# A change to a kernel

A Trainium2 kernel in raw Bass. Each change is traced through the code before it is run; then its result is given, and at the end why.

## The inputs

From the reference program:

~~~python
D_MODEL = 1024
BATCH = 1
SEQ = 1024
DEPTH = 1
DEC_BATCH = 1
DEC_SEQ = 512
PAST_LEN = 128
N_META = 16
GRID_W = 64
HEAD_DIM = 64
NA_HEADS = 8
NA_WIDTH = NA_HEADS * HEAD_DIM
NA_MAX_KH = 8
NA_KW = 16
DIFF_HEADS = 4
DIFF_WIDTH = DIFF_HEADS * 2 * HEAD_DIM
MIX_WIDTH = NA_WIDTH + DIFF_WIDTH
PROJ_WIDTH = 3 * NA_WIDTH + 3 * DIFF_WIDTH
Q_BLOCK = 128
ROPE_THETA = 10000.0
N_EXPERTS = 16
EC_CAPACITY_FACTOR = 2
D_FF_EXPERT = 2048
RMS_EPS = 1e-6
SUBLN_EPS = 1e-5
kernel_name = 'hymba_na_diffattn_ec_encoder'
_drawn_inputs = setup_inputs
def setup_inputs(seed: int = 0) -> dict:
    key = jax.random.key(seed)
    ks = jax.random.split(key, 20)
    f32 = jnp.float32
    nrm = lambda k, shape, s: jax.random.normal(k, shape, f32) * s
    return {
        'x_prompt': nrm(ks[0], (BATCH, SEQ, D_MODEL), 1.0),
        'x_sample': nrm(ks[1], (DEC_BATCH, DEC_SEQ, D_MODEL), 1.0),
        'meta_tokens': nrm(ks[2], (N_META, D_MODEL), 1.0),
        'norm_mix': 1.0 + nrm(ks[3], (DEPTH, D_MODEL), 0.01),
        'w_in': nrm(ks[4], (DEPTH, D_MODEL, PROJ_WIDTH), D_MODEL ** -0.5),
        'na_rpb': nrm(ks[5], (DEPTH, NA_HEADS, 2 * NA_MAX_KH - 1, 2 * NA_KW - 1), 0.02),
        'na_meta_bias': nrm(ks[6], (DEPTH, NA_HEADS, N_META), 0.02),
        'lambda_q1': nrm(ks[7], (DEPTH, HEAD_DIM), 0.1),
        'lambda_k1': nrm(ks[8], (DEPTH, HEAD_DIM), 0.1),
        'lambda_q2': nrm(ks[9], (DEPTH, HEAD_DIM), 0.1),
        'lambda_k2': nrm(ks[10], (DEPTH, HEAD_DIM), 0.1),
        'diff_subln': 1.0 + nrm(ks[11], (DEPTH, 2 * HEAD_DIM), 0.01),
        'w_out': nrm(ks[12], (DEPTH, MIX_WIDTH, D_MODEL), MIX_WIDTH ** -0.5),
        'norm_ffn': 1.0 + nrm(ks[13], (DEPTH, D_MODEL), 0.01),
        'w_router': nrm(ks[14], (DEPTH, D_MODEL, N_EXPERTS), D_MODEL ** -0.5),
        'w_gate': nrm(ks[15], (DEPTH, N_EXPERTS, D_MODEL, D_FF_EXPERT), D_MODEL ** -0.5),
        'w_up': nrm(ks[16], (DEPTH, N_EXPERTS, D_MODEL, D_FF_EXPERT), D_MODEL ** -0.5),
        'w_down': nrm(ks[17], (DEPTH, N_EXPERTS, D_FF_EXPERT, D_MODEL), D_FF_EXPERT ** -0.5),
        'final_norm': 1.0 + nrm(ks[18], (D_MODEL,), 0.01),
    }
def setup_inputs(seed=0):
    import zlib
    import numpy as np
    out = dict(_drawn_inputs(seed))
    spreads = {}
    factors = {'norm_mix': 4.65,
     'na_rpb': 8.0,
     'na_meta_bias': 8.0,
     'lambda_k1': 14.103,
     'lambda_q2': 5.126,
     'lambda_k2': 8.0,
     'diff_subln': 6.807,
     'norm_ffn': 4.663,
     'final_norm': 33.461,
     'lambda_q1': 4.076}
    for name, (base, spread) in spreads.items():
        noise = np.random.default_rng([zlib.crc32(name.encode()), seed]).standard_normal(out[name].shape)
        drawn = base * np.exp(spread * noise) if base else spread * noise
        out[name] = __import__('jax').numpy.asarray(drawn.astype(out[name].dtype))
    for name, factor in factors.items():
        out[name] = (out[name] * factor).astype(out[name].dtype)
    return out
~~~

## The kernel

This version passes the check below. Parts that the changes do not touch are left out, as marked.

~~~python
from contextlib import ExitStack
import numpy as np
import concourse.bass as bass
from concourse import mybir
f32 = mybir.dt.float32
f32r = mybir.dt.float32r
u32 = mybir.dt.uint32
ALU = mybir.AluOpType
ACT = mybir.ActivationFunctionType
AX = mybir.AxisListType
P = 128
D = 1024
KD = D // P
N_META = 16
GRID_W = 64
DH = 64
NA_HEADS = 8
N_PROMPT, N_SAMPLE = 1024, 512
N_REAL = N_PROMPT + N_SAMPLE
FULL = N_REAL // P
TAIL = 2 * N_META
NTOK = N_REAL + TAIL
NT = FULL + 1
# ... lines 24 to 26 left out
UNITS = 4
# ... lines 28 to 33 left out
KH, KW = 8, 16
MASKED = -1e30
RMS_EPS, SUB_EPS = 1e-6, 1e-5
LAMBDA_INIT = 0.2
QCOLS = ((0, 384), (384, 768), (768, 1152), (1152, NTOK))
QMAX = NTOK - 1152
FCH = 256
# ... lines 41 to 44 left out
NRAW, NW = 4, 6
MIXR = 4
LEAD = 4
WIN, QW, QR = 32, 16, 8
WSTART = (0, 8, 24, 32)
KROWS = (12, 12, 8)
KCOLS = tuple(n * WIN for n in KROWS)
SLOT = sum(KCOLS) + 3 * N_META
BOFF = (0, KCOLS[0] + N_META, KCOLS[0] + KCOLS[1] + 2 * N_META)
PADR = 8
BROWS = 16
VCH = 24
SLOT_DMAS = 2 * 5 + 3
CREDIT = 1
# ... lines 59 to 77 left out
        self.sem, self.base, self.n, self.total = sem, 0, 0, 0
# ... lines 79 to 92 left out
def build(nc, x_all, w_in, w_out, w_router, w_gate, w_up, w_down, rpb, meta_bias, lambdas, vecs,
          final_norm, rope, ident_in, flip_in, pair_mask, y):
    acc_d = nc.dram_tensor("residual_rows", (NTOK, D), f32, kind="Internal").ap()
    mix_d = nc.dram_tensor("mixed_heads", (NTOK, D), f32, kind="Internal").ap()
    h_d = nc.dram_tensor("normed_rows", (NTOK, D), f32, kind="Internal").ap()
    ROFF = 2 * KH - 1
    COFF = 2 * KW - 1
    FROWS = PADR + NA_HEADS * ROFF + PADR
    full_h = nc.dram_tensor("bias_full", (3, QW, FROWS, WIN), f32, kind="Internal")
    band_h = nc.dram_tensor("bias_band", (3, QW, NA_HEADS, BROWS, WIN), f32, kind="Internal")
    ctx = ExitStack()
    with ctx:
# ... lines 105 to 107 left out
        def at(name, shape, off, dt=f32):
            size = int(np.prod(shape[1:])) * 4
            assert start <= off and off + size <= limit, (name, off, size)
            spans.append((off, off + size, name))
            return nc.alloc_sbuf_tensor_at(name, list(shape), dt, offset=off)
        class Region:
            def __init__(self, off):
                self.off = off
            def __call__(self, name, shape, dt=f32):
                t = at(name, shape, self.off, dt)
                self.off += (int(np.prod(shape[1:])) * 4 + 31) // 32 * 32
                return t
        R = Region(start)
        ident = R("ident", [P, P])
        vec = R("vec", [P, 3 * KD])
# ... lines 123 to 131 left out
        rstd = R("rstd", [P, 2, 1])
# ... lines 133 to 137 left out
        pmask = R("pmask", [2 * N_META, P])
# ... lines 139 to 143 left out
        ms_d = R("ms_d", [P, NT, UNITS])
        rstd_d = R("rstd_d", [P, NT, UNITS])
        const_end = R.off
        R = Region(const_end)
        hT_hi = R("hT_hi", [P, KD, NTOK], f32r)
        hT_lo = R("hT_lo", [P, KD, NTOK], f32r)
        after_h = R.off
        wq_hi = R("wq_hi", [P, 3, KD, P], f32r)
        wq_off = R.off
# ... lines 153 to 175 stand in the diff
        e_df = R("e_df", [P, 2, 2, N_PROMPT + N_META])
# ... lines 177 to 187 stand in the diff
        wo_lo = R("wo_lo", [P, KD, D], f32r)
        w_rt = R("w_rt", [P, KD, N_EXP])
        assert R.off <= after_h
        R = Region(after_w)
# ... lines 192 to 198 left out
        R = Region(after_h)
# ... lines 200 to 215 left out
        R = Region(const_end)
# ... lines 217 to 229 left out
        R = Region(const_end)
# ... lines 231 to 234 left out
        ps = ctx.enter_context(nc.psum_tensor("ps", [P, 8 * 512], f32))
        BANK = 512
        def sem(name):
            return ctx.enter_context(nc.semaphore(name))
# ... lines 239 to 241 left out
        vm_ready = sem("vm_ready")
        lam_dot, lam_exp = sem("lam_dot"), sem("lam_exp")
        x_in = [sem(f"x_in{b}") for b in range(2)]
        ss_ready, ms_ready, rstd_ready = sem("ss_ready"), sem("ms_ready"), sem("rstd_ready")
        xn_ready, xT_ready, h_ready = sem("xn_ready"), sem("xT_ready"), sem("h_ready")
        h_scaled, h_hi_done = sem("h_scaled"), sem("h_hi_done")
        w_qkv_in, pj_ready = [sem(f"w_qkv_in{j}") for j in range(3)], sem("pj_ready")
        wq_hi_done, wq_lo_done = sem("wq_hi_done"), sem("wq_lo_done")
        pj_evac, vt_ready, v_evac = sem("pj_evac"), sem("vt_ready"), sem("v_evac")
        vw_in = [sem(f"vw_in{b}") for b in range(4)]
# ... lines 252 to 257 stand in the diff
        swp_in, qk_rot = sem("swp_in"), sem("qk_rot")
        df_ms, df_msn = sem("df_ms"), sem("df_msn")
        df_s, df_m, df_e, df_c = sem("df_s"), sem("df_m"), sem("df_e"), sem("df_c")
# ... lines 261 to 286 left out
        xf_in = [sem(f"xf_in{n}") for n in range(FULL // 2)]
# ... lines 288 to 301 left out
        CHUNKS = [(which, c) for which in range(3) for c in range(4)]
        NCH = len(CHUNKS)
# ... lines 304 to 315 left out
        def window(tile, f, kind, block):
            base = (4 * GRID_W, 0, N_PROMPT)[kind]
            rows = tile[f, base:base + KROWS[kind] * GRID_W].rearrange("p (r k) -> p r k", k=GRID_W)
            return rows[:, :, WSTART[block]:WSTART[block] + WIN]
        def queries(tile, f, kind, block):
            base = kind * QR * GRID_W + block * P
# ... lines 322 to 327 stand in the diff
            return (1 - a) * w
        def exps(a, w):
            mid = KCOLS[0] + N_META
            return (slice(mid - N_META - w, mid), slice(mid, mid + N_META + w))[a]
# ... lines 332 to 336 left out
        FILLS = [(h, n, min(P, np_ - n)) for h, np_ in ((full_h, 3 * QW * FROWS * WIN // 1024),
                                                        (band_h, 3 * QW * NA_HEADS * BROWS * WIN // 1024))
                 for n in range(0, np_, P)]
        DIAGS = 5
# ... lines 341 to 344 left out
        PAIRS = FULL // 2
# ... lines 346 to 351 left out
        def bcast(handle, off, dims):
            row = int(np.prod(handle.shape[1:]))
            return bass.AP(tensor=handle, offset=off, ap=[[row, handle.shape[0]]] + dims)
        @block.sync
        def _(sp):
            for b in range(2):
                for done in (xn2_out[b], y_out[b]):
                    sp.sem_inc(done, CREDIT)
# ... lines 360 to 385 stand in the diff
                              ap=[[FROWS * WIN + 1, n], [WIN, NA_HEADS * ROFF], [1, KW]])
                sp.dma_start(dst, src).then_inc(diag_in, 16)
            def edge(ct, c, n, k0):
                row0 = PADR - (n - 1)
                rows = NA_HEADS * ROFF + n - 1
                src = bass.AP(tensor=rpb.tensor, offset=row0 * COFF + KW - 1 - c, ap=[[COFF - 1, n], [COFF, rows], [1, KW]])
                dst = bass.AP(tensor=full_h, offset=((ct * QW + c) * FROWS + row0) * WIN + k0,
# ... lines 393 to 417 stand in the diff
                    for a in range(2):
                        h = 2 * u + a
                        first = PADR + h * ROFF if table is full_h else h * BROWS
                        src = bass.AP(tensor=table, offset=(ct * QW * rows + first + row0) * WIN,
                                      ap=[[WIN, nr], [rows * WIN, QW], [1, nrow * WIN]])
                        dst = bass.AP(tensor=bias, offset=(QW * r0 * 2 + b) * 2 * SLOT + a * (SLOT + N_META) + at_col,
                                      ap=[[4 * SLOT, nr * QW], [1, nrow * WIN]])
                        sp.dma_start(dst, src).then_inc(bias_in[b], 16)
# ... lines 426 to 434 left out
                for kind in range(3):
                    w = KCOLS[kind]
                    dst = bass.AP(tensor=bias, offset=b * 2 * SLOT + BOFF[kind] + w,
                                  ap=[[4 * SLOT, P], [SLOT - w, 2], [1, N_META]])
                    sp.dma_start(dst, meta_bias[2 * u:2 * u + 2, :].partition_broadcast(P)).then_inc(bias_in[b], 16)
            def swap_halves(u, c):
                g = ROPES * u + c
                sp.wait_ge(pj_evac, NCH * (UNITS + u) + c + 1)
                if g >= 1:
                    sp.wait_ge(qk_rot, g)
                src = (qTs, kTs)[c // 4][u % 2]
                c0, c1 = QCOLS[c % 4]
                cols = slice(c0, c1)
                for q in range(4):
                    o = q ^ 1
                    sp.dma_start(swp[32 * q:32 * q + 32, 0:c1 - c0], src[32 * o:32 * o + 32, cols]).then_inc(swp_in, 16)
            def load_windows(u, block):
                sp.wait_ge(v_evac, 4 * (u + 1) + CREDIT)
                if u > 0:
                    sp.wait_ge(na_o, NS * (u - 1) + max(s for s, x in enumerate(NA) if x[2] == block) + 1)
                for r in range(4):
                    p0 = (r % 2) * GRID_W + WSTART[block]
                    at_p = WIN * (3 - r)
                    sp.dma_start(v_na[at_p:at_p + WIN, block::4, :],
                                 v0[p0:p0 + WIN, r // 2:FULL:2, :]).then_inc(vw_in[block], 16)
            sp.wait_ge(band_in, 16)
            sp.wait_ge(bias_clear, 1)
            for i in range(2):
                load_bias(i)
            load_w(1, 0)
            for block in range(4):
# ... lines 466 to 471 stand in the diff
                        swap_halves(0, s - 1)
                    if s in (4, 8, 12):
                        load_w(u + 2, s // 4 - 1)
# ... lines 475 to 481 left out
                    if s >= 2:
# ... lines 483 to 486 left out
                        if kind is None:
                            sp.dma_start(mix_d[N_REAL:NTOK, u * P:u * P + P], mix[0:TAIL, g % MIXR, :]).then_inc(mix_out[g % MIXR], 16)
                        else:
                            dst = bass.AP(tensor=mix_d.tensor, offset=first_token(kind, block) * D + u * P,
                                          ap=[[GRID_W * D, QR], [D, QW], [1, P]])
                            sp.dma_start(dst, mix[:, g % MIXR, :]).then_inc(mix_out[g % MIXR], 16)
            for u in range(UNITS):
                if u == UNITS - 1:
                    sp.wait_ge(pj_ready, NCH * ITERS + CREDIT)
# ... lines 496 to 508 left out
            def c_loads(T):
# ... lines 510 to 515 left out
                sp.dma_start(xr[0:rows, b, :], x_all[row:row + rows, :]).then_inc(xr_in[b], 16)
# ... lines 517 to 533 left out
            with sp.Fori(0, N_EXP) as e:
                one = bass.ds(e, 1)
                for n in range(PIECES):
                    sp.wait_ge(lo_done, PIECES * e + n + 1)
                    if n < GU:
                        c = n // 2
                        src = (w_gate, w_up)[n % 2][one, :, c * FCH:(c + 1) * FCH].rearrange("o (k p) f -> p (o k) f", p=P)
                        dst = raw[:, n % NRAW, :].rearrange("p (k f) -> p k f", f=FCH)
                    else:
                        c = n - GU
                        src = w_down[one, :, c * P:(c + 1) * P].rearrange("o (m p) n -> p (o m) n", p=P)
                        dst = raw[:, n % NRAW, :].rearrange("p (m n) -> p m n", n=P)
                    sp.dma_start(dst, src).then_inc(raw_in[n % NRAW], 16)
# ... lines 547 to 551 left out
            with sp.Fori(0, PAIRS) as i:
                for b in range(2):
                    sp.wait_ge(y3, 2 * i + b + 1 + CREDIT)
                    sp.dma_start(y[bass.ds((2 * i + b) * P, P), :], yo[:, b, :]).then_inc(y_out[b], 16)
            for b in range(2):
                sp.wait_ge(y_out[b], 16 * PAIRS + CREDIT)
        @block.scalar
        def _(act):
            own = Chain(act_own)
            def copy(out, in_, scale=1.0):
                return act.activation(out, in_, ACT.Copy, scale=scale)
            for started in (df_sq, affT_evac):
# ... lines 564 to 598 stand in the diff
                if which == 2:
                    act.wait_ge(vt_ready, 4 * uu + c)
                    copy(vT[:, 0:c1 - c0], ps[:, off:off + c1 - c0]).then_inc(pj_evac, 1)
                elif which == 1 and uu < UNITS:
# ... lines 603 to 608 left out
                    ins.then_inc(pj_evac, 1)
                elif which == 1:
                    copy(kTs[uu % 2][:, c0:c1], ps[:, off:off + c1 - c0]).then_inc(pj_evac, 1)
                elif uu >= UNITS:
                    copy(qTs[uu % 2][:, c0:c1], ps[:, off:off + c1 - c0], DH ** -0.5).then_inc(pj_evac, 1)
                else:
                    for kind in range(3):
                        r0, r1 = max(6 * c, QR * kind), min(6 * c + 6, QR * (kind + 1))
                        if r0 < r1:
                            src = ps[:, off + (r0 - 6 * c) * GRID_W:off + (r1 - 6 * c) * GRID_W]
                            dst = qTs[uu % 2][:, kind * QR * GRID_W:(kind + 1) * QR * GRID_W]
                            dst = dst.rearrange("p (b r k) -> p r b k", b=4, r=QR)
                            ins = copy(dst[:, r0 - QR * kind:r1 - QR * kind, :, :],
                                       src.rearrange("p (r b k) -> p r b k", b=4, k=QW), DH ** -0.5)
# ... lines 623 to 640 stand in the diff
                        split_wq(u + 1, 2)
                    if s >= 1:
# ... lines 643 to 647 left out
                        if kind is not None:
                            w = KCOLS[kind]
                            copy(et_na[:, 0, 0:w], ps[:, 4 * BANK:4 * BANK + w]).then_inc(na_et_a, 1)
                    if s < NS:
                        ct, kind, block = NA[s]
                        rows, w = (TAIL, 0) if kind is None else (P, KCOLS[kind])
                        for a in range(2):
# ... lines 655 to 657 left out
                            act.activation(e_na[0:rows, exps(a, w)], e_na[0:rows, exps(a, w)], ACT.Exp,
                                           bias=nmax[0:rows, a, 0:1], scale=-1.0,
                                           accum_out=ssum[0:rows, s % 4, a:a + 1]).then_inc(na_e, 1)
            def split_wo(k):
                if k == 0:
                    act.wait_ge(w_out_in, 32)
                copy(wo_hi[:, k, :], w_out_sb[:, k, :]).then_inc(wo_hi_done, 1)
# ... lines 665 to 702 left out
            def mix_hi(T):
# ... lines 704 to 707 left out
                for h in range(2):
                    k0 = h * KD // 2
                    src = ps[:, h * BANK:(h + 1) * BANK].rearrange("p (k r) -> p k r", r=P)
                    copy(mixT_hi[:, b, k0:k0 + KD // 2, 0:rows], src[:, :, 0:rows],
                         vec[:, 2 * KD + k0:2 * KD + k0 + 1]).then_inc(mixT_hi_done, 1)
            def softmax_rows(T):
                b, rows, row = T % 2, c_rows(T), c_tile(T) * P
                act.wait_ge(lg_max, T + 1)
                act.activation(lg_e[0:rows, b, :], ps[0:rows, 6 * BANK:6 * BANK + N_EXP], ACT.Exp,
                               bias=nmax[0:rows, b, 0:1], accum_out=ssum[0:rows, b, 0:1]).then_inc(lg_exp, 1)
# ... lines 718 to 762 left out
            def result_rows(e, half):
                act.wait_ge(yt_ready, 2 * e + half + 1)
# ... lines 765 to 768 left out
            def expert(e, last):
                for m in range(NF):
# ... lines 771 to 773 left out
                    src = ps[:, 2 * (m % 2) * BANK:2 * (m % 2 + 1) * BANK].rearrange("p (j n) -> p j n", j=2)
                    copy(part[:, m % 2, :, :], src[:, :, SLOTS:2 * SLOTS]).then_inc(part_done, 1)
# ... lines 776 to 783 left out
                for d in range(KD):
# ... lines 785 to 794 left out
                    copy(y_part[:, d % 2, :], ps[:, off:off + SLOTS]).then_inc(ypart_done, 1)
                result_rows(e, 1)
            act.sem_inc(ye_a, 1)
            act.wait_ge(o_ready, NT)
# ... lines 799 to 810 left out
        def _(dve):
            own = Chain(dve_own)
            for started in (xn_ready, h_scaled, wq_lo_done, v_evac, na_sb, na_mix, df_et_d, df_mix, y3, sum_done,
                            yT_done):
                dve.sem_inc(started, CREDIT)
# ... lines 816 to 821 stand in the diff
                                         scale=1.0, scalar=0.0, op0=ALU.mult, op1=ALU.add,
                                         accum_out=lam_s[:, n:n + 1]).then_inc(lam_dot, 1)
            dve.wait_ge(lam_exp, 1)
            own.mark(dve.tensor_tensor(neglam[:, :], lam_e[:, 1:2], lam_e[:, 0:1], ALU.subtract))
# ... lines 826 to 873 stand in the diff
                if j == 0 and 0 < uu <= UNITS:
                    for block in range(4):
                        dve.wait_ge(vw_in[block], 64 * uu)
                src = ps[:, 5 * BANK:6 * BANK].rearrange("p (j n) -> p j n", n=P)
                ins = dve.tensor_copy(dst[:, 3 * j:3 * j + 3, :], src[:, 0:3, :])
                if j == 3:
                    ins = dve.tensor_copy(dst[0:TAIL, FULL, :], src[0:TAIL, 3, :])
# ... lines 881 to 886 stand in the diff
                parts = []
                for lo, hi, base in ((0, N_PROMPT, 0), (N_PROMPT, N_REAL, N_PROMPT)):
                    lo, hi = max(lo, c0), min(hi, c1)
                    if lo < hi:
                        parts.append((lo, hi, cos[:, lo - base:hi - base], sin[:, lo - base:hi - base]))
                if c1 == NTOK:
# ... lines 893 to 901 left out
                dve.tensor_tensor(dst[:, c0:c1], dst[:, c0:c1], swp[:, 0:c1 - c0], ALU.add).then_inc(qk_rot, 1)
            def na_mix_part(u, n):
# ... lines 904 to 910 left out
                    dve.wait_ge(mix_out[g % MIXR], 16 * (g // MIXR))
                dve.tensor_tensor(mix[0:rows, g % MIXR, :].rearrange("p (a d) -> p a d", a=2),
# ... lines 913 to 922 stand in the diff
                dve.tensor_tensor(v_meta[:, :], v0[0:TAIL, FULL, :], pmask[:, :], ALU.mult).then_inc(vm_ready, 1)
                for s in range(NS + 2):
                    n = s - 2 if u < UNITS - 1 else s - 10
                    if 0 <= n < 4:
                        evac_v(u + 1, n)
# ... lines 928 to 940 left out
                    if s < NS:
# ... lines 942 to 947 left out
                        rows, w, k = (TAIL, 0, 0) if kind is None else (P, KCOLS[kind], kind)
                        apart(dve)
                        for a in range(2):
                            c0 = a * SLOT + BOFF[k] + (KCOLS[0] if kind is None and a == 0 else 0)
                            dve.tensor_tensor_reduce(
                                out=e_na[0:rows, exps(a, w)], in0=ps[0:rows, a * BANK:a * BANK + w + N_META],
# ... lines 954 to 961 stand in the diff
                        split_wq(u + 1, 2)
                    if u == UNITS - 1 and 0 <= s - 2 < ROPES:
                        rotate(0, s - 2)
            def split_wo(k):
                dve.wait_ge(wo_hi_done, k + 1)
                dve.tensor_tensor(wo_lo[:, k, :], w_out_sb[:, k, :], wo_hi[:, k, :].bitcast(f32),
                                  ALU.subtract).then_inc(wo_lo_done, 1)
            for u in range(UNITS):
                last = u == UNITS - 1
                dve.wait_ge(df_ms, u + 1)
                for t0, nt, rows in ((0, FULL, P), (FULL, 1, TAIL)):
                    src = ps[0:rows, 0:2 * BANK].rearrange("p (c n) -> p c n", c=2)
# ... lines 974 to 983 left out
                for s in range(DS + 3 + last):
                    if not last and 0 <= s - 10 < 4:
                        evac_v(UNITS + u + 1, s - 10)
                    if 0 <= s - 1 < DS:
# ... lines 988 to 997 left out
                        dve.scalar_tensor_tensor(out=e_df[0:rows, b, 0, 0:w], in0=e_df[0:rows, b, 1, 0:w],
                                                 scalar=sr[0:rows, b, :], in1=e_df[0:rows, b, 0, 0:w],
                                                 op0=ALU.mult, op1=ALU.add).then_inc(df_c, 1)
# ... lines 1001 to 1059 left out
            def mix_lo(T):
                b, rows = T % 2, c_rows(T)
                for h in range(2):
                    dve.wait_ge(mixT_hi_done, 2 * T + h + 1)
                    k0 = h * KD // 2
                    src = ps[:, h * BANK:(h + 1) * BANK].rearrange("p (k r) -> p k r", r=P)
# ... lines 1066 to 1205 left out
            def expert(e, last):
                dve.wait_ge(ye_a, 2 * e + 1)
                dve.wait_ge(ye_d, 2 * e + 1)
                dve.tensor_copy(gate_cur[:, :].rearrange("p (h o) -> p h o", o=1),
                                gateT[:, :, bass.ds(e, 1)]).then_inc(gate_cp, 1)
                for m in range(NF):
                    i = NF * e + m
                    dve.wait_ge(part_done, i + 1)
                    src = ps[:, 2 * (m % 2) * BANK:2 * (m % 2 + 1) * BANK].rearrange("p (j n) -> p j n", j=2)
# ... lines 1215 to 1221 left out
                    dve.tensor_tensor(hf[:, m % 2, :], sil[:, m % 2, :], gusum[:, m % 2, 1, :],
                                      ALU.mult).then_inc(hf_done, 1)
# ... lines 1224 to 1247 left out
            with dve.Fori(0, PAIRS) as i:
                for b in range(2):
                    dve.wait_ge(rstd3, 2 * i + b + 1 + CREDIT)
                    dve.wait_ge(y_out[b], 16 * i + CREDIT)
                    dve.scalar_tensor_tensor(out=yo[:, b, :], in0=xf[:, bass.ds(2 * i + b, 1), :].rearrange("p o d -> p (o d)"),
                                             scalar=rstd[:, b, :], in1=g_fin[:, :], op0=ALU.mult,
                                             op1=ALU.mult).then_inc(y3, 1)
        @block.tensor
        def _(pe):
# ... lines 1257 to 1276 stand in the diff
                        pe.wait_ge(pj_evac, NCH * uu + n - banks + 1)
                off = bank * BANK
                for k in range(4 * half, 4 * half + 4):
                    for j, (wt, x) in enumerate(((wq_hi, hT_hi), (wq_hi, hT_lo), (wq_lo, hT_hi))):
                        ins = pe.matmul(ps[:, off:off + c1 - c0], wt[:, p, k, :], x[:, k, c0:c1],
                                        start=(k == 0 and j == 0), stop=(k == KD - 1 and j == 2))
# ... lines 1283 to 1289 stand in the diff
                for n in range(3):
                    ins = pe.transpose(ps[:, 5 * BANK + n * P:5 * BANK + n * P + P], vT[:, n * P:n * P + P], ident[:, :])
                if j == 3:
                    ins = pe.transpose(ps[0:TAIL, 5 * BANK + 3 * P:6 * BANK], vT[:, 3 * P:3 * P + TAIL], ident[:, :])
# ... lines 1294 to 1305 stand in the diff
                    ct, kind, block = NA[s]
                    pe.wait_ge(na_sb, 2 * (u * NS + s) + CREDIT)
                    if kind is None:
# ... lines 1309 to 1326 left out
                def transposed(n):
# ... lines 1328 to 1331 left out
                    if kind is None:
                        apart(pe)
                        pe.transpose(ps[0:2 * N_META, 3 * BANK:3 * BANK + TAIL], e_na[0:TAIL, both],
                                     ident[0:TAIL, 0:TAIL]).then_inc(na_t, 1)
# ... lines 1336 to 1342 left out
                    pe.transpose(ps[0:2 * N_META, 3 * BANK:3 * BANK + P], e_na[:, both], ident[:, :]).then_inc(na_t, 1)
# ... lines 1344 to 1381 left out
            for u in range(UNITS):
                last = u == UNITS - 1
                qT, kT = qTs[u % 2], kTs[u % 2]
# ... lines 1385 to 1670 left out
    rope = np.stack([np.concatenate([c, c, c, c]), np.concatenate([-s, s, -s, s])]).astype(np.float32)
# ... lines 1672 to 1700 left out
~~~

## The check

Each version is built for the chip and then run in the instruction-level simulator with its race detector on. The run must end, and the outputs must be finite and agree with the reference within bounds. A version can fail by a data race, a semaphore race, a deadlock, NaN or inf, wrong values, a read of memory that it has not written, or a refusal by the build. The simulator fills memory that was never written with NaN and refuses most reads of bytes that still belong to an earlier tile.

## Change 1, to the kernel above

~~~diff
--- before.py
+++ after.py
@@ -153,23 +153,30 @@
         wq_lo = R("wq_lo", [P, 3, KD, P], f32r)
         wqkv = at("wqkv", [P, 3, KD, P], wq_off)
         after_w = R.off
-        qTs = [R(f"qT{b}", [P, NTOK]) for b in range(2)]
+        qTs, kTs = [R("qT0", [P, NTOK])], []
         fill_off = R.off
-        kTs = [R(f"kT{b}", [P, NTOK]) for b in range(2)]
+        kTs += [R("kT0", [P, NTOK])]
+        late_off = R.off
+        qTs += [R("qT1", [P, NTOK])]
+        kTs += [R("kT1", [P, NTOK])]
         mix = R("mix", [P, MIXR, P])
+        after_mix = R.off
         vT = R("vT", [P, QMAX])
+        cos_off = R.off
         cos = R("cos", [P, N_PROMPT + N_META])
         sin = R("sin", [P, N_PROMPT + N_META])
+        after_sin = R.off
         swp = R("swp", [P, QMAX])
         kind_off = R.off
         v0 = R("v0", [P, NT, P])
         after_v0 = R.off
         v_na = R("v_na", [P, VCH, P])
         v_meta = R("v_meta", [2 * N_META, P])
-        bias = R("bias", [P, 2, 2 * SLOT])
         e_na = R("e_na", [P, 2 * (KCOLS[0] + N_META)])
         et_na = R("et_na", [P, 2, KCOLS[0]])
         et_meta = R("et_meta", [2 * N_META, P])
+        after_na = R.off
+        bias = R("bias", [P, 2, 2 * SLOT])
         mask_fill = at("mask_fill", [P, 1024], fill_off)
         R = Region(after_v0)
         vs = [v0, R("v1", [P, NT, P])]
@@ -177,11 +184,16 @@
         et_df = R("et_df", [P, 2, 9 * P])
         nsm = R("nsm", [P, 2, NT * N_META])
         nmm = R("nmm", [P, 2, NT])
-        R = Region(kind_off)
+        R = Region(after_v0)
         xt = R("xt", [P, 2, D])
         xn = R("xn", [P, 2, D])
+        assert R.off <= after_na
+        R = Region(late_off)
+        h_full = R("h_full", [P, 2, KD, P])
+        assert R.off <= after_mix
+        R = Region(cos_off)
         junk = R("junk", [P, 2, D])
-        h_full = at("h_full", [P, 2, KD, P], after_w)
+        assert R.off <= after_sin
         R = Region(const_end)
         w_out_sb = R("w_out_sb", [P, KD, D])
         wo_hi = R("wo_hi", [P, KD, D], f32r)
@@ -252,6 +264,7 @@
         mix_out = [sem(f"mix_out{b}") for b in range(MIXR)]
         fill_ready, fill_in, diag_in = sem("fill_ready"), sem("fill_in"), sem("diag_in")
         band_in, bias_clear, tables_in = sem("band_in"), sem("bias_clear"), sem("tables_in")
+        pmask_in = sem("pmask_in")
         mask_ready, bias_in = sem("mask_ready"), [sem(f"bias_in{b}") for b in range(2)]
         na_s, na_sb, na_e, na_t = sem("na_s"), sem("na_sb"), sem("na_e"), sem("na_t")
         na_et_a, na_et_d, na_o, na_mix = sem("na_et_a"), sem("na_et_d"), sem("na_o"), sem("na_mix")
@@ -322,6 +335,10 @@
             return tile[f, base:base + P]
         def order(uu):
             return (2, 0, 1) if uu < UNITS else (0, 1, 2)
+        def chunk_of(uu, n):
+            return (n % 3, n // 3) if uu == 0 else (n // 4, n % 4)
+        def x_rows(t):
+            return TAIL if t == FULL else P
         def main_at(a):
             return a * N_META
         def meta_at(a, w):
@@ -360,26 +377,33 @@
             sp.dma_start(ident[:, :], ident_in).then_inc(const_in, 16)
             sp.dma_start(vec[:, :], vecs).then_inc(const_in, 16)
             sp.dma_start(lam4[:, :, :], lambdas.partition_broadcast(P)).then_inc(const_in, 16)
-            def x_pair(i):
-                for b in range(2):
-                    sp.wait_ge(xn_ready, 2 * i + CREDIT)
-                    sp.dma_start(xt[:, b, :], x_all[(2 * i + b) * P:(2 * i + b + 1) * P, :]).then_inc(x_in[b], 16)
-            x_pair(0)
-            sp.dma_start(cos[:, :], rope[0]).then_inc(tables_in, 16)
-            sp.dma_start(sin[:, :], rope[1]).then_inc(tables_in, 16)
-            sp.dma_start(pmask[:, :], pair_mask).then_inc(tables_in, 16)
+            def load_x(t):
+                b, rows = t % 2, x_rows(t)
+                if t >= 2:
+                    sp.wait_ge(xn_ready, t - 1 + CREDIT)
+                sp.dma_start(xt[0:rows, b, :], x_all[t * P:t * P + rows, :]).then_inc(x_in[b], 16)
+            for t in range(2):
+                load_x(t)
             def load_w(uu, j):
-                if uu > 0:
+                if uu == 1:
+                    sp.wait_ge(pj_ready, NCH - 2 + j + CREDIT)
+                elif uu > 1:
                     sp.wait_ge(pj_ready, NCH * (uu - 1) + 4 * (j + 1) + CREDIT)
                 kind, u = uu // UNITS, uu % UNITS
                 col = (3 * kind + order(uu)[j]) * NA_W + u * P
                 sp.dma_start(wqkv[:, j, :, :], w_in_v[:, :, col:col + P]).then_inc(w_qkv_in[j], 16)
-            for j in range(3):
-                load_w(0, j)
+            load_w(0, 0)
+            sp.dma_start(pmask[:, :], pair_mask).then_inc(pmask_in, 16)
+            load_x(2)
+            load_w(0, 1)
+            load_x(3)
+            load_w(0, 2)
+            load_x(4)
             sp.wait_ge(fill_ready, 1)
             for h, n, rows in FILLS:
                 dst = bass.AP(tensor=h, offset=n * 1024, ap=[[1024, rows], [1, 1024]])
                 sp.dma_start(dst, mask_fill[0:rows, :]).then_inc(fill_in, 16)
+            load_x(5)
             def diagonal(ct, c, n, k0, off):
                 src = bass.AP(tensor=rpb.tensor, offset=PADR * COFF + off, ap=[[0, n], [COFF, NA_HEADS * ROFF], [1, KW]])
                 dst = bass.AP(tensor=full_h, offset=((ct * QW + c) * FROWS + PADR) * WIN + k0,
@@ -393,25 +417,25 @@
                               ap=[[(FROWS + 1) * WIN, n], [WIN, rows], [1, KW]])
                 sp.dma_start(dst, src).then_inc(diag_in, 16)
             half = KW // 2
-            for i in range(1, PAIRS):
-                x_pair(i)
-                if i == 2:
-                    sp.wait_ge(fill_in, 16 * len(FILLS))
-                    edge(0, 0, half, 0)
-                    diagonal(0, half, QW - half, 0, half - 1)
-                    diagonal(1, 0, QW, 0, half - 1)
-                if i == 3:
-                    diagonal(2, 0, half + 1, half, half - 1)
-                    edge(2, half + 1, QW - half - 1, KW)
-                if i == 5:
-                    sp.wait_ge(diag_in, 16 * DIAGS)
-                    src = bass.AP(tensor=full_h, offset=(PADR + 4) * WIN,
-                                  ap=[[FROWS * WIN, 3 * QW], [ROFF * WIN, NA_HEADS], [1, KH * WIN]])
-                    dst = bass.AP(tensor=band_h, offset=4 * WIN,
-                                  ap=[[NA_HEADS * BROWS * WIN, 3 * QW], [BROWS * WIN, NA_HEADS], [1, KH * WIN]])
-                    sp.dma_start(dst, src).then_inc(band_in, 16)
-            sp.wait_ge(xn_ready, 2 * PAIRS + CREDIT)
-            sp.dma_start(xt[0:TAIL, 0, :], x_all[N_REAL:NTOK, :]).then_inc(x_in[0], 16)
+            load_x(6)
+            sp.wait_ge(fill_in, 16 * len(FILLS))
+            edge(0, 0, half, 0)
+            diagonal(0, half, QW - half, 0, half - 1)
+            load_x(7)
+            diagonal(1, 0, QW, 0, half - 1)
+            load_x(8)
+            diagonal(2, 0, half + 1, half, half - 1)
+            edge(2, half + 1, QW - half - 1, KW)
+            load_x(9)
+            load_x(10)
+            sp.wait_ge(diag_in, 16 * DIAGS)
+            src = bass.AP(tensor=full_h, offset=(PADR + 4) * WIN,
+                          ap=[[FROWS * WIN, 3 * QW], [ROFF * WIN, NA_HEADS], [1, KH * WIN]])
+            dst = bass.AP(tensor=band_h, offset=4 * WIN,
+                          ap=[[NA_HEADS * BROWS * WIN, 3 * QW], [BROWS * WIN, NA_HEADS], [1, KH * WIN]])
+            sp.dma_start(dst, src).then_inc(band_in, 16)
+            load_x(11)
+            load_x(12)
             def load_bias(i):
                 u, ct, b = i // 3, i % 3, i % 2
                 def piece(table, rows, at_col, r0, nr, row0, nrow):
@@ -466,6 +490,8 @@
                 load_windows(0, block)
             for j in range(1, 3):
                 load_w(1, j)
+            sp.dma_start(cos[:, :], rope[0]).then_inc(tables_in, 16)
+            sp.dma_start(sin[:, :], rope[1]).then_inc(tables_in, 16)
             for u in range(UNITS):
                 for s in range(NS + 2):
                     if u == UNITS - 1 and 0 <= s - 1 < ROPES:
@@ -564,35 +590,25 @@
                 act.sem_inc(started, CREDIT)
             act.wait_ge(lam_dot, 2)
             act.activation(lam_e[:, :], lam_s[:, :], ACT.Exp).then_inc(lam_exp, 1)
-            def a_tile(b, count, rows):
-                act.wait_ge(x_in[b], count)
+            def squares(t):
+                b, rows = t % 2, x_rows(t)
+                if t >= 2:
+                    act.wait_ge(rstd_ready, t - 1 + CREDIT)
+                act.wait_ge(x_in[b], 16 * (t // 2) + 16)
                 act.activation(junk[0:rows, b, :], xt[0:rows, b, :], ACT.Square,
                                scale=D ** -0.5, accum_out=ms[0:rows, b, :]).then_inc(ss_ready, 1)
-            def a_squares(i):
-                for b in range(2):
-                    act.wait_ge(rstd_ready, 2 * i + CREDIT)
-                    a_tile(b, 16 * i + 16, P)
-            def h_parts(i, bs, rows):
-                for b in bs:
-                    act.wait_ge(h_scaled, 2 * i + b + 1 + CREDIT)
-                    copy(hT_hi[:, :, bass.ds((2 * i + b) * P, rows)], h_full[:, b, :, 0:rows]).then_inc(h_hi_done, 1)
+            def h_part(t):
+                b, rows = t % 2, x_rows(t)
+                act.wait_ge(h_scaled, t + 1 + CREDIT)
+                copy(hT_hi[:, :, t * P:t * P + rows], h_full[:, b, :, 0:rows]).then_inc(h_hi_done, 1)
             def split_wq(uu, j):
                 act.wait_ge(w_qkv_in[j], 16 * (uu + 1))
                 for h in range(2):
                     ks = slice(4 * h, 4 * h + 4)
                     copy(wq_hi[:, j, ks, :], wqkv[:, j, ks, :]).then_inc(wq_hi_done, 1)
-            a_squares(0)
-            with act.Fori(1, PAIRS) as i:
-                a_squares(i)
-                h_parts(i - 1, (0, 1), P)
-            act.wait_ge(rstd_ready, 2 * PAIRS + CREDIT)
-            a_tile(0, 16 * PAIRS + 16, TAIL)
-            h_parts(PAIRS - 1, (0, 1), P)
-            for j in range(3):
-                split_wq(0, j)
-            h_parts(PAIRS, (0,), TAIL)
             def evac(uu, n, bank):
-                which, c = order(uu)[n // 4], n % 4
+                slot, c = chunk_of(uu, n)
+                which = order(uu)[slot]
                 c0, c1 = QCOLS[c]
                 off = bank * BANK
                 act.wait_ge(pj_ready, NCH * uu + n + 1 + CREDIT)
@@ -623,18 +639,28 @@
                     if c == 3:
                         ins = copy(qTs[uu % 2][:, N_REAL:NTOK], ps[:, off + N_REAL - c0:off + NTOK - c0], DH ** -0.5)
                     ins.then_inc(pj_evac, 1)
+            squares(0)
+            squares(1)
+            for j in range(3):
+                split_wq(0, j)
+                squares(j + 2)
+                h_part(j)
             act.wait_ge(fill_in, 16 * len(FILLS))
             for n in range(NCH):
+                if n + 5 < NT:
+                    squares(n + 5)
+                if n < NT - 4:
+                    h_part(n + 3)
+                if n == NT - 5:
+                    h_part(n + 4)
                 evac(0, n, 6 + n % 2)
-                if n == 7:
-                    split_wq(1, 0)
-            split_wq(1, 1)
+            split_wq(1, 0)
             for u in range(UNITS):
                 for s in range(NS + 1):
                     if 0 <= s - 1 < NCH:
                         evac(u + 1, s - 1, 6 + (s - 1) % 2)
-                    if u == 0 and s == 2:
-                        split_wq(1, 2)
+                    if u == 0 and s in (1, 4):
+                        split_wq(1, 1 + s // 4)
                     if s in (6, 10):
                         split_wq(u + 2, s // 4 - 1)
                     if u > 0 and s == 2:
@@ -816,6 +842,7 @@
             dve.sem_inc(lo_done, NRAW)
             dve.memset(half_neg[:, :], -0.5).then_inc(consts_dve, 1)
             dve.memset(mask_fill[:, :], MASKED).then_inc(fill_ready, 1)
+            dve.memset(bias[:, :, :], MASKED).then_inc(bias_clear, 1)
             dve.wait_ge(const_in, 16 * 3)
             for n in range(2):
                 dve.tensor_tensor_reduce(out=lam4[:, 2 * n, :], in0=lam4[:, 2 * n, :], in1=lam4[:, 2 * n + 1, :],
@@ -826,48 +853,33 @@
             own.settle(dve)
             own.mark(dve.tensor_scalar(neglam[:, :], neglam[:, :], -LAMBDA_INIT, None, ALU.add))
             own.flat()
-            def a_norm(i, bs, rows):
-                for b in bs:
-                    dve.wait_ge(rstd_ready, 2 * i + b + 1 + CREDIT)
-                    dve.wait_ge(xT_ready, 2 * i + CREDIT)
-                    dve.tensor_scalar(xn[0:rows, b, :], xt[0:rows, b, :], rstd[0:rows, b, :], None,
-                                      ALU.mult).then_inc(xn_ready, 1)
-            def a_scale(i, bs, rows):
-                for b in bs:
-                    dve.wait_ge(xT_ready, 2 * i + b + 1 + CREDIT)
-                    src = ps[:, 2 * b * BANK:(2 * b + 2) * BANK].rearrange("p (k r) -> p k r", r=P)
-                    dve.tensor_tensor(h_full[:, b, :, 0:rows], src[:, :, 0:rows],
-                                      bcast(vec, 0, [[1, KD], [0, rows]]), ALU.mult).then_inc(h_scaled, 1)
-            def h_parts(i, bs, rows):
-                for b in bs:
-                    dve.wait_ge(h_hi_done, 2 * i + b + 1)
-                    cols = bass.ds((2 * i + b) * P, rows)
-                    dve.tensor_tensor(hT_lo[:, :, cols], h_full[:, b, :, 0:rows], hT_hi[:, :, cols].bitcast(f32),
-                                      ALU.subtract).then_inc(h_ready, 1)
+            def a_norm(t):
+                b, rows = t % 2, x_rows(t)
+                dve.wait_ge(rstd_ready, t + 1 + CREDIT)
+                if t >= 2:
+                    dve.wait_ge(xT_ready, t - 1 + CREDIT)
+                dve.tensor_scalar(xn[0:rows, b, :], xt[0:rows, b, :], rstd[0:rows, b, :], None,
+                                  ALU.mult).then_inc(xn_ready, 1)
+            def a_scale(t):
+                b, rows = t % 2, x_rows(t)
+                dve.wait_ge(xT_ready, t + 1 + CREDIT)
+                if t >= 2:
+                    dve.wait_ge(h_ready, t - 1)
+                src = ps[:, 2 * b * BANK:(2 * b + 2) * BANK].rearrange("p (k r) -> p k r", r=P)
+                dve.tensor_tensor(h_full[:, b, :, 0:rows], src[:, :, 0:rows],
+                                  bcast(vec, 0, [[1, KD], [0, rows]]), ALU.mult).then_inc(h_scaled, 1)
+            def h_rest(t):
+                b, rows = t % 2, x_rows(t)
+                dve.wait_ge(h_hi_done, t + 1)
+                cols = slice(t * P, t * P + rows)
+                dve.tensor_tensor(hT_lo[:, :, cols], h_full[:, b, :, 0:rows], hT_hi[:, :, cols].bitcast(f32),
+                                  ALU.subtract).then_inc(h_ready, 1)
             def split_wq(uu, j):
                 for h in range(2):
                     ks = slice(4 * h, 4 * h + 4)
                     dve.wait_ge(wq_hi_done, 6 * uu + 2 * j + h + 1)
                     dve.tensor_tensor(wq_lo[:, j, ks, :], wqkv[:, j, ks, :], wq_hi[:, j, ks, :].bitcast(f32),
                                       ALU.subtract).then_inc(wq_lo_done, 1)
-            a_norm(0, (0, 1), P)
-            a_scale(0, (0, 1), P)
-            with dve.Fori(1, PAIRS) as i:
-                a_norm(i, (0, 1), P)
-                h_parts(i - 1, (0, 1), P)
-                dve.wait_ge(h_ready, 2 * i)
-                a_scale(i, (0, 1), P)
-            a_norm(PAIRS, (0,), TAIL)
-            h_parts(PAIRS - 1, (0, 1), P)
-            for j in range(3):
-                split_wq(0, j)
-            dve.wait_ge(h_ready, FULL)
-            a_scale(PAIRS, (0,), TAIL)
-            h_parts(PAIRS, (0,), TAIL)
-            dve.memset(bias[:, :, :], MASKED).then_inc(bias_clear, 1)
-            dve.wait_ge(tables_in, 16 * 3)
-            dve.wait_ge(fill_in, 16 * len(FILLS))
-            dve.memset(ms_d[:, :, :], 1.0)
             def evac_v(uu, j):
                 dst = vs[(uu - UNITS) % 2] if uu >= UNITS else v0
                 dve.wait_ge(vt_ready, 4 * uu + j + 1)
@@ -881,6 +893,8 @@
                 ins.then_inc(v_evac, 1)
             def rotate(u, c):
                 g = ROPES * u + c
+                if g == 0:
+                    dve.wait_ge(tables_in, 32)
                 dst = (qTs, kTs)[c // 4][u % 2]
                 c0, c1 = QCOLS[c % 4]
                 dve.wait_ge(swp_in, 64 * (g + 1))
@@ -913,10 +927,21 @@
                                   ps[0:rows, 2 * BANK:2 * BANK + P].rearrange("p (a d) -> p a d", a=2),
                                   rec[0:rows, n % 4, :].rearrange("p (a o) -> p a o", o=1).to_broadcast([rows, 2, DH]),
                                   ALU.mult).then_inc(na_mix, 1)
-            for j in range(4):
-                evac_v(0, j)
+            for t in range(NT + 2):
+                if t < NT:
+                    a_norm(t)
+                if 0 <= t - 2 < NT:
+                    h_rest(t - 2)
+                if 0 <= t - 1 < NT:
+                    a_scale(t - 1)
+                if 1 <= t <= 3:
+                    split_wq(0, t - 1)
+                if t in (5, 8, 11):
+                    evac_v(0, (t - 5) // 3)
+            dve.wait_ge(pmask_in, 16)
+            dve.memset(ms_d[:, :, :], 1.0)
+            evac_v(0, 3)
             split_wq(1, 0)
-            split_wq(1, 1)
             for u in range(UNITS):
                 if u > 0:
                     dve.wait_ge(na_o, NS * u)
@@ -954,8 +979,8 @@
                                 in1=bias[0:rows, i % 2, c0:c0 + w + N_META],
                                 scale=-1.0, scalar=3e38, op0=ALU.add, op1=ALU.min,
                                 accum_out=nmax[0:rows, a, 0:1]).then_inc(na_sb, 1)
-                    if u == 0 and s == 2:
-                        split_wq(1, 2)
+                    if u == 0 and s in (1, 4):
+                        split_wq(1, 1 + s // 4)
                     if s in (6, 10):
                         split_wq(u + 2, s // 4 - 1)
                     if u > 0 and s == 2:
@@ -1257,20 +1282,18 @@
             for started in (xT_ready, pj_ready, h2_ready):
                 pe.sem_inc(started, CREDIT)
             pe.wait_ge(const_in, 16 * 3)
-            def a_tiles(i, bs, rows):
-                for b in bs:
-                    pe.wait_ge(xn_ready, 2 * i + b + 1 + CREDIT)
-                    pe.wait_ge(h_scaled, 2 * i + CREDIT)
-                    for k in range(KD):
-                        off = 2 * b * BANK + k * P
-                        ins = pe.transpose(ps[:, off:off + rows], xn[0:rows, b, k * P:(k + 1) * P], ident[0:rows, 0:rows])
-                    ins.then_inc(xT_ready, 1)
-            with pe.Fori(0, PAIRS) as i:
-                a_tiles(i, (0, 1), P)
-            a_tiles(PAIRS, (0,), TAIL)
+            def a_tile(t):
+                b, rows = t % 2, x_rows(t)
+                pe.wait_ge(xn_ready, t + 1 + CREDIT)
+                if t >= 2:
+                    pe.wait_ge(h_scaled, t - 1 + CREDIT)
+                for k in range(KD):
+                    off = 2 * b * BANK + k * P
+                    ins = pe.transpose(ps[:, off:off + rows], xn[0:rows, b, k * P:(k + 1) * P], ident[0:rows, 0:rows])
+                ins.then_inc(xT_ready, 1)
             def project(uu, n, half, bank, banks):
-                p = n // 4
-                c0, c1 = QCOLS[n % 4]
+                p, c = chunk_of(uu, n)
+                c0, c1 = QCOLS[c]
                 if half == 0:
                     pe.wait_ge(wq_lo_done, 6 * uu + 2 * p + 2 + CREDIT)
                     if n >= banks:
@@ -1283,7 +1306,7 @@
                 if half == 1:
                     ins.then_inc(pj_ready, 1)
             def v_rows(uu, j):
-                pe.wait_ge(pj_evac, NCH * uu + 4 * order(uu).index(2) + j + 1)
+                pe.wait_ge(pj_evac, 3 * j + 1 if uu == 0 else NCH * uu + 4 * order(uu).index(2) + j + 1)
                 if j > 0:
                     pe.wait_ge(v_evac, 4 * uu + j + CREDIT)
                 c0, c1 = QCOLS[j]
@@ -1294,12 +1317,19 @@
                 ins.then_inc(vt_ready, 1)
             ets = [sum(1 for x in NA[:n + 1] if x[1] is not None) for n in range(NS)]
             per_a = ets[-1]
-            pe.wait_ge(h_ready, NT)
+            for t in range(3):
+                a_tile(t)
             for n in range(NCH):
+                if n < NT - 4:
+                    a_tile(n + 3)
+                if n == NT - 5:
+                    a_tile(n + 4)
+                if n % 3 == 0:
+                    pe.wait_ge(h_ready, min(n + 3, NT) if n < 9 else NT)
                 for half in range(2):
                     project(0, n, half, 6 + n % 2, 2)
-                if 0 <= n - 1 < 4:
-                    v_rows(0, n - 1)
+                if n % 3 == 1:
+                    v_rows(0, n // 3)
             for u in range(UNITS):
                 qT, kT = qTs[u % 2], kTs[u % 2]
                 def scores(s):
~~~

### Trace

1. The diff, hunk by hunk.
 - SBUF: order becomes qT0, kT0, qT1, kT1, mix; `bias` moves behind `et_meta`; `xt`/`xn` go to `after_v0`, `h_full` to `late_off`, `junk` to `cos_off`.
 - Semaphore `pmask_in` is new. Helpers `chunk_of` and `x_rows` are new.
 - sync: x is loaded per tile, weights and bias-table DMAs are interleaved, `load_w(1, j)` gets a new wait, and cos/sin load late.
 - scalar: `squares`/`h_part` per tile, mixed with `evac(0, n)`; the unit-1 weight splits move.
 - vector: early `bias` memset, per-tile norm/scale/rest, `evac_v(0, j)` inside the loop, `tables_in` wait moved into `rotate`.
 - tensor: `a_tile` (banks 0-3) mixed with projections (6, 7) and v transposes (5).

2. Space and overlays, in bytes. qT/kT take 6272 each, mix 2048, cos and sin 4160 each. SLOT = 384+384+256+48 = 1072, so bias is 17152. From `after_v0` to `after_na`: 12288+512+3200+3072+512 = 19584; xt+xn = 16384 fits. h_full 8192 fits in 6272·2+2048 = 14592. junk 8192 fits in 8320. mask_fill 4096 lies inside kT0. The asserts hold, and the sum of the reordered buffers is unchanged.

3. Does an early evacuation overwrite live phase-A data? `evac(0, n)` writes vT, qT0 and kT0. vT and qT0 carry no overlay now. kT0 holds mask_fill, and the scalar queue runs `act.wait_ge(fill_in, 16 * len(FILLS))` before the loop. `evac_v` writes v0, which xt has left. Closed.

4. Who frees xt/xn for v_na, v_meta, e_na and et_na? `load_windows` waits `v_evac` for 4+1 = 5, reached by `evac_v(0, 3)`, which stands behind all of `a_norm` and `a_scale`. `a_scale(12)` waits `xT_ready` 14, so every xn read is over. v_meta and e_na are written later by the vector engine. The 384 bytes of et_na that meet xn are written after `h_part(12)`, itself behind `h_scaled`. Closed.

5. Are qT1/kT1 (h_full) and cos/sin (junk) free in time? `evac(1, 0)` waits `pj_ready` 14; project(0, 9) waited `h_ready` 13, so `h_rest(12)` has read h_full. The cos DMA stands behind `load_w(1, 2)`, which waits 12-2+2+1 = 13, past project(0, 11) and hence past every square. The first reader has `if g == 0: dve.wait_ge(tables_in, 32)`, both DMAs in full. pmask's first printed reader follows `pmask_in` 16. Any other engine's wait on `tables_in` is left out.

6. Slot reuse per tile, middle trip t = 6, b = 0. load_x(6) waits `xn_ready` 6 = five norms plus credit, i.e. `a_norm(4)` done. squares(6) waits `rstd_ready` 6, tile 4. a_norm(6) waits `xT_ready` 6, tile 4 transposed. a_tile(6) waits `h_scaled` 6, tile 4 scaled out of banks 0-1. a_scale(6) waits `h_ready` 5, tile 4 subtracted. Each two-slot buffer is covered. x_in[0] must be 16·3+16 = 64 for squares(6), and load_x(8) cannot start before norm 6, so increments do not mix. The gpsimd code that makes rstd is left out; its inputs arrive in the old order, and ss_ready(t) now implies a_norm(t-2), so reuse of rstd stays ordered.

7. Weights. wqkv and wq_lo share bytes at `wq_off`. For uu = 0 slot j is last read at n = 9+j; `load_w(1, j)` waits `NCH - 2 + j + CREDIT` = 11+j, which is pj_ready after n = 9+j. So both wq_lo and wq_hi slot j are free when the DMA and then `split_wq(1, j)` run. The split counts 6·uu+2j+h+1 keep order: `1 + s // 4` gives 1 at s = 1 and 2 at s = 4. Slot 1 is first used at n = 4, slot 2 at n = 8. The exact PE position in that loop is left out, but scalar evacuates n at s = n+1 with two banks, so PE cannot reach n = 4 before scalar is past n = 2, after the split at s = 1.

8. Start of the interleave: can it lock? SP order is x0, x1, w0, x2, w1, x3, w2, x4. Scalar does split(0,0), squares(2), h_part(0), split(0,1), squares(3), h_part(1). Vector at t = 1 norms 1, scales 0, splits slot 0; at t = 2 norms 2, subtracts 0, scales 1. h_part(0) needs only t = 1. h_part(1) needs norm 2, whose square precedes it. Even if gpsimd waits for a pair, squares(3) also precedes h_part(1). No cycle.

9. n = 0: PE runs a_tile(3), then waits `h_ready` 3, given by h_rest(2) at t = 4. That trip first needs a_norm(4), square 4 being in the prologue; a pairwise gpsimd would need square 5, which scalar issues at n = 0 before h_part(3). h_rest(2) needs h_part(2), fed by a_scale(2) at t = 3. Then evac(0,0) runs, and v_rows(0,0) at n = 1 waits `pj_evac` 1; evac_v(0,0) at t = 5 receives it. h_part(4) is fed at t = 5 before that evac_v, and a_tile(4) opens PE's n = 1.

10. Middle: n = 3 waits `h_ready` 6, h_rest(5) at t = 7, which needs norm 7 (square at scalar n = 2, `xT_ready` 7 = a_tile(5) at n = 2) and h_part(5) at scalar n = 2. None depends on project(0,3). n = 4: v_rows(0,1) waits `pj_evac` 4, and `v_evac` 2 from t = 5; evac_v(0,1) at t = 8 follows. n = 6 waits 9, from t = 10, where square 10 is at scalar n = 5 and square 11 opens n = 6, ahead of evac(0,6). Progress holds.

11. Last trips: n = 7's v_rows(0,2) feeds evac_v at t = 11. n = 8 issues a_tile(11) and a_tile(12); the latter needs norm 12 at t = 12, with `xT_ready` 12 = a_tile(10), and `h_scaled` 12 = scale 10 at t = 11. Scalar n = 8 does h_part(11), then h_part(12) fed by t = 13, whose h_rest(11) needs only h_part(11). n = 9 waits 13, from t = 14, the last of NT+2 = 15 trips. Columns 1152..1567 are tiles 9-12, all ready. evac_v(0,3) follows the loop.

12. PSUM: transposes use banks 2b, 2b+1 under `h_scaled`; bank 5 is under `v_evac`; banks 6/7 wait `pj_evac` n-1. Attention scores in banks 0-1 follow the `h_ready` 13 wait. No two accumulation groups are open in a bank at once.

13. Moved bias: the memset is first on the vector queue and no phase-A buffer meets its new bytes; load_bias waits `bias_clear`. In the differential phase e_df now covers e_na and et_na. Were their readers ordered? Those are PE reads, and the Trainium skill's page on TensorE states that matmuls complete in program order; v_na under e_df had the same kind of reader. nsm now lies over bias, whose reader is the vector engine's `tensor_tensor_reduce`; nsm's writer is left out.

14. Correctness of chunk mapping: `chunk_of(0, n)` is used by both evac and project, and v chunk c sits at n = 3c, matching `3 * j + 1`. Later units keep n // 4, which swap_halves' count expects.

15. Nothing printed breaks. The riskiest access is the unit-1 weight load over wq_lo, closed by `pj_ready, NCH - 2 + j + CREDIT`; next is the three-engine interleave, traced without a cycle. Remaining doubt lies in the unseen gpsimd code. Forecast: it passes.

Verdict before the run: it passes the check (chance of passing: 84 in 100).

### Result

The version failed with a data race.

~~~text
RaceCondition: Single-core race (core 0)
READ(v0_87) without proper synchronization with prior op WRITE(v0_87) which is DVE instruction #60, but this READ is only synchronized with DVE instructions through #57.
Prior Instruction I-7097 : DVE TensorCopy out=[dt.float32@v0_87_set+1536:[[1664, 32], [1, 128]]] in=[dt.float32@ps_set+2944:[[4096, 32], [1, 128]]]  update:S[v_evac]++1
Current Instruction I-7102 : DVE TensorTensor out=[dt.float32@v_meta_89_set:[[128, 32], [1, 128]]] in=[dt.float32@v0_87_set+1536:[[1664, 32], [1, 128]], dt.float32@pmask_65_set:[[128, 32], [1, 128]]] op=AluOpType.mult  update:S[vm_ready]++1
~~~

## Trying a fix

DVE reads `v0[0:TAIL, FULL, :]` for `v_meta` while DVE #60, the 32-row `tensor_copy` of `evac_v(0, 3)`, may still be writing it; the read is ordered only through #57. Queue order does not make a same-engine read-after-write safe. Before the change, `split_wq(1, 1)` stood between them. Its `wq_hi_done` count followed scalar's split, `w_qkv_in[1]` and `load_w(1, 1)`, which sync issues after `load_windows` waits `v_evac` 5. Moving that split to s = 1 removed the chain; `split_wq(1, 0)` lacks it, since `load_w(1, 0)` precedes `load_windows`. The read needs its own wait, `v_evac` at 4 * (u + 1) + CREDIT, placed directly before it so every unit is covered without moving the split back. `h_rest` and the `bias` reader get their orders through `h_hi_done` and `bias_clear`.

~~~diff
--- before.py
+++ after.py
@@ -946,4 +946,5 @@
                 if u > 0:
                     dve.wait_ge(na_o, NS * u)
+                dve.wait_ge(v_evac, 4 * (u + 1) + CREDIT)
                 dve.tensor_tensor(v_meta[:, :], v0[0:TAIL, FULL, :], pmask[:, :], ALU.mult).then_inc(vm_ready, 1)
                 for s in range(NS + 2):
~~~

At unit u exactly 4 * (u + 1) evacuations plus the credit stand earlier on the vector queue, so the wait completes without any later instruction and covers DVE #60. Later `v_evac` increments follow the wait, so no semaphore race arises. `vm_ready` implies finished v0 rows, as it did before the patch. The remaining risk is a second fault hidden behind this one: an ordering that the moved split also carried, or a left-out wait on `tables_in`. Chance of passing: 80 in 100.

The patched version passed the check.

The pass confirms that the added `v_evac` wait orders the read, and the check reports no second fault behind this one; the patched version was not run on a chip. The patch cures the fault and leaves `split_wq(1, 1)` at s = 1. It gives up no part of the change. The same wait could stand once before the unit loop for u = 0; whether later units need it rests on left-out lines.

## Why change 1 failed

The rule is that a Vector read of bytes which an earlier Vector instruction wrote needs a wait that proves the write complete, or an explicit drain; queue order is not enough. The race detector enforces it, and the Trainium skill's Vector page says the same of read-after-write. Before the change the wait inside `split_wq(1, 1)` gave that proof.

That page also reports that one intervening vector op removed the staleness it measured. Both halves of `split_wq(1, 0)` intervene here, so harm on a chip is unlikely.

The trace in hindsight. Step 3 followed v0 only as a destination, and step 4 called v_meta "written later by the vector engine"; neither asked what orders that instruction's read of `v0[0:TAIL, FULL, :]`. Step 7 examined the moved `split_wq(1, 1)` for wqkv, wq_lo and wq_hi reuse, its counts and the first use of its slot, and did not list what its removed wait had protected. The printed sync order, four `load_windows` and then `for j in range(1, 3): load_w(1, j)`, showed that this wait carried `v_evac` 5. PE offers no substitute: `v_rows(0, j)` waits at most for `v_evac` 4.

Step 13 is also wrong that the bias memset is first on the vector queue: the memsets of `half_neg` and `mask_fill` precede it. Its "Those are PE reads" leaves out the scalar engine, whose in-place `ACT.Exp` also reads e_na. Its use of matmul program order does not order another engine's write to e_df after PE reads. Step 15's "Nothing printed breaks" is false: the unordered write and read of v0 both stand in the printed code.

To carry over. When a change moves a waiting instruction past a read, trace which earlier writes that wait proved complete through other queues, including writes by the reading Vector engine itself. Require that a remaining wait, or for the Vector engine's own writes an explicit drain, proves each of those writes to the bytes read complete, directly or through other queues.
